# A change to a kernel

A Trainium2 kernel in Tile. Each change is traced through the code before it is run; then its result is given, and at the end why.

## The inputs

From the reference program:

~~~python
D_MODEL = 1024
BATCH = 1
SEQ = 2048
DEPTH = 1
CHUNK = 64
Q_BLOCK = 128
SB_HEADS = 16
SB_HEAD_DIM = 64
SB_WIDTH = SB_HEADS * SB_HEAD_DIM
CV_WIDTH = D_MODEL
CV_KERNEL = 31
LN_EPS = 1e-5
DEEPNORM_ALPHA = (2.0 * DEPTH) ** 0.25
DEEPNORM_BETA = (8.0 * DEPTH) ** -0.25
SPLIT_SIZES = (SB_WIDTH, SB_WIDTH, SB_WIDTH, SB_WIDTH, CV_WIDTH, CV_WIDTH, CV_WIDTH, D_MODEL, D_MODEL)
IN_WIDTH = sum(SPLIT_SIZES)
SPLIT_POINTS = tuple(int(i) for i in np.cumsum(SPLIT_SIZES)[:-1])
kernel_name = "stickbreak_conformer_gated_hybrid"
_first_inputs = setup_inputs
_narrow_inputs = setup_inputs
_drawn_inputs = setup_inputs
def setup_inputs(seed: int = 0) -> dict:
    key = jax.random.key(seed)
    ks = jax.random.split(key, 14)
    n = lambda kk, shape: jax.random.normal(kk, shape, dtype=jnp.float32)
    x = n(ks[0], (BATCH, SEQ, D_MODEL))
    ln_in_g = 1.0 + 0.02 * n(ks[1], (D_MODEL,))
    ln_in_b = 0.02 * n(ks[2], (D_MODEL,))
    w_in = n(ks[3], (DEPTH, D_MODEL, IN_WIDTH)) * D_MODEL ** -0.5
    w_sb_proj = n(ks[4], (DEPTH, SB_WIDTH, D_MODEL)) * (SB_WIDTH ** -0.5) * DEEPNORM_BETA
    conv_w = n(ks[5], (DEPTH, CV_KERNEL, CV_WIDTH)) * CV_KERNEL ** -0.5
    conv_b = 0.02 * n(ks[6], (DEPTH, CV_WIDTH))
    conv_ln_g = 1.0 + 0.02 * n(ks[7], (DEPTH, CV_WIDTH))
    conv_ln_b = 0.02 * n(ks[8], (DEPTH, CV_WIDTH))
    w_cv_proj = n(ks[9], (DEPTH, CV_WIDTH, D_MODEL)) * (CV_WIDTH ** -0.5) * DEEPNORM_BETA
    w_out = n(ks[10], (DEPTH, D_MODEL, D_MODEL)) * (D_MODEL ** -0.5) * DEEPNORM_BETA
    ln_post_g = 1.0 + 0.02 * n(ks[11], (DEPTH, D_MODEL))
    ln_post_b = 0.02 * n(ks[12], (DEPTH, D_MODEL))
    return {"x": x, "ln_in_g": ln_in_g, "ln_in_b": ln_in_b, "w_in": w_in,
            "w_sb_proj": w_sb_proj, "conv_w": conv_w, "conv_b": conv_b,
            "conv_ln_g": conv_ln_g, "conv_ln_b": conv_ln_b, "w_cv_proj": w_cv_proj,
            "w_out": w_out, "ln_post_g": ln_post_g, "ln_post_b": ln_post_b}
def setup_inputs(seed=0):
    import zlib
    import numpy as np
    out = dict(_first_inputs(seed))
    spreads = {}
    factors = {'ln_in_b': 2.759,
     'conv_b': 8.0,
     'conv_ln_g': 8.0,
     'conv_ln_b': 8.0,
     'ln_post_g': 2.829,
     'ln_post_b': 2.887}
    for name, (base, spread) in spreads.items():
        noise = np.random.default_rng([zlib.crc32(name.encode()), seed]).standard_normal(out[name].shape)
        drawn = base * np.exp(spread * noise) if base else spread * noise
        out[name] = __import__('jax').numpy.asarray(drawn.astype(out[name].dtype))
    for name, factor in factors.items():
        out[name] = (out[name] * factor).astype(out[name].dtype)
    return out
def setup_inputs(seed=0):
    out = dict(_narrow_inputs(seed))
    wider = {'conv_ln_g': 6.74, 'conv_ln_b': 7.01, 'ln_post_g': 3.18, 'ln_post_b': 3.18}
    for name, times in wider.items():
        mean = out[name].mean()
        out[name] = (mean + times * (out[name] - mean)).astype(out[name].dtype)
    return out
def setup_inputs(seed=0):
    import zlib
    import numpy as np
    out = dict(_drawn_inputs(seed))
    spreads = {}
    factors = {}
    for name, (base, spread) in spreads.items():
        noise = np.random.default_rng([zlib.crc32(name.encode()), seed]).standard_normal(out[name].shape)
        drawn = base * np.exp(spread * noise) if base else spread * noise
        out[name] = __import__('jax').numpy.asarray(drawn.astype(out[name].dtype))
    for name, factor in factors.items():
        out[name] = (out[name] * factor).astype(out[name].dtype)
    return out
~~~

## The kernel

This version passes the check below. Parts that the changes do not touch are left out, as marked.

~~~python
from contextlib import ExitStack
import concourse.bass as bass
import concourse.tile as tile
from concourse import mybir
from concourse.masks import make_identity
from concourse._compat import with_exitstack
F32 = mybir.dt.float32
F32R = mybir.dt.float32r
AF = mybir.ActivationFunctionType
ALU = mybir.AluOpType
P = 128
S = 2048
D = 1024
KB = D // P
CH = 512
NCH = S // CH
HALF = 1024
NPAIR = 8
KW = 31
EPS = 1e-5
ALPHA = 2.0 ** 0.25
QS = 0.125
# ... lines 23 to 33 stand in the diff
N1 = 2
O0 = 25
# ... lines 36 to 43 stand in the diff
COL_Q, COL_K, COL_V, COL_Z, COL_CV, COL_CG, COL_ZC, COL_GS, COL_GC = [i * D for i in range(9)]
@with_exitstack
def layer_kernel(ctx: ExitStack, tc, x, w_in, w_sb, w_cv, w_out, vecs, cw, rows, out):
    nc = tc.nc
    PS = bass.MemoryType.PSUM
    ctx.enter_context(tc.manual_schedule(engines={mybir.EngineType.PE}))
    const = ctx.enter_context(tc.tile_pool(name="const", bufs=1))
    ident = const.tile([P, P], F32, name="ident")
    make_identity(nc, ident)
    ones = const.tile([P, P], F32, name="ones")
    nc.gpsimd.memset(ones, 1.0 / D)
    vec = const.tile([P, 5, KB], F32, name="vec")
    g_in, b_in, c_b, c_g, c_lb = (vec[:, i, :] for i in range(5))
    cwt = const.tile([P, KB, KW], F32, name="cwt")
    csum = const.tile([P, KB, (KW + 1) // 2], F32, name="csum")
    def load_const():
        nc.sync.dma_start(out=vec, in_=vecs)
        nc.sync.dma_start(out=cwt, in_=cw)
        nc.vector.tensor_copy(out=csum, in_=cwt[:, :, KW - 1::-2])
# ... lines 63 to 69 stand in the diff
        return tc.dram_tile(shape, dt, name=name)
    def dma(dst, src):
        nc.sync.dma_start(out=dst.bitcast(F32) if dst.dtype == F32R else dst,
                          in_=src.bitcast(F32) if src.dtype == F32R else src)
    CM = [(c, m) for c in range(NCH) for m in range(KB)]
    asb = {(c, m): dram([P, CH], F32, f"asb{c}_{m}") for c, m in CM}
    acv = {(c, m): dram([P, CH], F32, f"acv{c}_{m}") for c, m in CM}
    mdr = {(c, m): dram([P, CH], F32, f"mdr{c}_{m}") for c, m in CM}
    pdr = {(c, m): dram([P, CH], F32, f"pdr{c}_{m}") for c, m in CM}
    qdr = {(c, m): dram([2, P, CH], F32R, f"qdr{c}_{m}") for c, m in CM}
    kdr = {(c, m): dram([2, P, CH], F32R, f"kdr{c}_{m}") for c, m in CM}
    vtd = {(c, m): dram([P, CH], F32, f"vtd{c}_{m}") for c, m in CM}
# ... lines 82 to 88 stand in the diff
        nc.scalar.activation(hi, src, AF.Copy)
        nc.vector.tensor_tensor(out=lo, in0=src, in1=hi.bitcast(F32), op=ALU.subtract)
    def negmean(mr):
        nm = sm.tile([P, 1], F32, name="nm")
        nc.gpsimd.tensor_scalar(out=nm, in0=mr[:, 0:1], scalar1=mr[:, 1:2], scalar2=-1.0, op0=ALU.mult, op1=ALU.mult)
        return nm
# ... lines 95 to 101 stand in the diff
    sm = ctx.enter_context(tc.tile_pool(name="sm", bufs=4))
    mm_p = ctx.enter_context(tc.tile_pool(name="mmp", bufs=2, space=PS))
    tp_p = ctx.enter_context(tc.tile_pool(name="tpp", bufs=2, space=PS))
    def st(dt=F32):
        return sg_p.tile([P, CH], dt, name="st", tag="st", bufs=7)
# ... lines 107 to 116 stand in the diff
        return hi, lo
    class Fill:
        def __init__(self):
            self.pieces = []
            self.blocks = []
            self.later = []
        def add(self, cost, fn):
            self.pieces.append((cost, fn))
            for e in self.later:
                e[0] -= 1
            due = [e[1] for e in self.later if e[0] <= 0]
            self.later = [e for e in self.later if e[0] > 0]
            self.pieces += due
        def delay(self, n, cost, fn):
            self.later.append([n, (cost, fn)])
        def weights(self, n):
            if n < len(self.blocks) and "w" not in self.blocks[n]:
                self.blocks[n]["w"] = load_w(*self.blocks[n]["src"])
        def parts(self, src, col, xs, use, *by):
# ... lines 136 to 138 left out
            def chunk(c, acts):
                box = {}
                def piece(g):
                    if g == 0:
                        self.weights(me)
                        box["ps"] = mm_p.tile([P, CH], F32, name="mm")
                        box["by"] = [load(c) for load in by]
                    wh, wl = b["w"]
                    xh, xl = acts()
                    for kb in (2 * g, 2 * g + 1):
                        for n, (l, r) in enumerate(((wh, xh), (wh, xl), (wl, xh))):
                            nc.tensor.matmul(box["ps"], lhsT=l[:, kb], rhs=r[kb], start=(kb == 0 and n == 0),
                                             stop=(kb == KB - 1 and n == 2))
# ... lines 152 to 155 left out
            return [chunk(c, acts) for c, acts in xs], (0, lambda: self.weights(me + 1))
        def extend(self, pieces):
            for p_ in pieces:
                self.add(*p_)
        def soon(self, items, first=1, every=1):
            for k, p_ in enumerate(items):
                self.delay(first + every * k, *p_)
        def block(self, src, col, xs, use, *by, after=None):
            chunks, nxt = self.parts(src, col, xs, use, *by)
            for n, ((c, _), p_) in enumerate(zip(xs, chunks)):
                for g, piece in enumerate(p_):
                    self.add(*piece)
                    if n == 0 and g == 1:
# ... lines 169 to 191 stand in the diff
    xt = {}
    def half(h):
# ... lines 194 to 242 stand in the diff
            split(ps, hi, lo)
# ... lines 244 to 250 stand in the diff
            nc.scalar.activation(v, ps, AF.Copy)
            dma(vtd[c, i], v)
            n = CH - 1
            nc.vector.tensor_tensor(out=vs[c][:, :n], in0=v[:, 1:], in1=v[:, :n], op=ALU.subtract)
            if c == NCH - 1:
                nc.gpsimd.tensor_scalar(out=vs[c][:, n:], in0=v[:, n:], scalar1=-1.0, scalar2=None, op0=ALU.mult)
            else:
                nc.gpsimd.tensor_tensor(out=vs[c][:, n:], in0=vnext[:, i:i + 1], in1=v[:, n:], op=ALU.subtract)
            if c:
                nc.gpsimd.tensor_copy(out=vnext[:, i:i + 1], in_=v[:, 0:1])
        def turn(c):
            tp = tpt()
            for j in range(4):
                nc.tensor.transpose(out=tp[:, j * P:(j + 1) * P], in_=vs[c][:, j * P:(j + 1) * P], identity=ident)
            for a in range(2):
                t = st(F32R)
# ... lines 267 to 273 stand in the diff
            nc.scalar.activation(s, ps, AF.Sigmoid)
            nc.vector.tensor_tensor(out=s, in0=ps, in1=s, op=ALU.mult)
            dma(gat[c, i, e], s)
        return use
    def sig_to(i, e):
        def use(c, ps):
            s = st()
            nc.scalar.activation(s, ps, AF.Sigmoid)
            dma(gat[c, i, e], s)
# ... lines 283 to 313 stand in the diff
            y0 = u0[:, :HN]
            nc.scalar.activation(y1, u1[:, :HN], AF.Identity, scale=csum[:, m, 0:1], bias=c_b[:, m:m + 1])
            yield
            def tap(dst, src, j, t, first):
                nc.vector.scalar_tensor_tensor(out=dst, in0=src[:, j:j + HN], scalar=t, in1=first, op0=ALU.mult, op1=ALU.add)
            for j in range(1, H0):
                tap(y1, u1, j, csum[:, m, j:j + 1], y1)
                yield
            nc.vector.tensor_tensor(out=d0, in0=u0[:, :n], in1=u1[:, :n], op=ALU.subtract)
            yield
            nc.vector.tensor_tensor(out=u1[:, :n - 1], in0=u0[:, 1:n], in1=u1[:, :n - 1], op=ALU.subtract)
            yield
            for j in range(H0):
# ... lines 327 to 332 stand in the diff
                ysum[h] = cv_p.tile([P, 2, HN], F32, name="ys")
            for e, y in enumerate((y0, y1)):
                dma(ydr[h, m][:, e], y)
                if m == 0:
                    nc.vector.tensor_copy(out=ysum[h][:, e], in_=y)
# ... lines 338 to 351 stand in the diff
    def conv_ln(c):
        nb = CH // P
        box = {}
        hs = slice(c % 2 * 256, c % 2 * 256 + 256)
        h = c // 2
        def copied(ps):
            dst = sg_p.tile([P, CH], F32, name="mu", bufs=1)
            nc.scalar.activation(dst, ps, AF.Copy)
            return dst
        def s2(m):
            y = st()
            dma(y.rearrange("p (e n) -> p e n", e=2), ydr[h, m][:, :, hs])
            nc.vector.tensor_tensor(out=y, in0=y, in1=box["mu"], op=ALU.subtract)
            dma(ydq[h, m][:, :, hs], y.rearrange("p (e n) -> p e n", e=2))
            nc.scalar.activation(y, y, AF.Square)
            if m == 0:
                box["sq"] = sg_p.tile([P, CH], F32, name="sum", bufs=1)
# ... lines 369 to 371 left out
        def m1():
            box["mu"] = sg_p.tile([P, CH], F32, name="mu", bufs=1)
            dma(box["mu"], mud[c])
        def m2():
            ps = mm_p.tile([P, CH], F32, name="mm")
# ... lines 377 to 382 left out
        def m3():
            ps = mm_p.tile([P, CH], F32, name="mm")
# ... lines 385 to 400 left out
        return ([m1] + wait + [(lambda m=m: s2(m)) for m in range(KB)] + wait + [m2] + wait + [m3]
# ... lines 402 to 406 left out
        sums = {}
# ... lines 408 to 416 left out
            def load():
                for c in chunks:
                    qs = slice(a * 64, a * 64 + 64)
                    qd[c] = kv.tile([P, CH], F32R, name="qd", bufs=4)
                    for e in range(2):
                        dma(qd[c][e * 64:e * 64 + 64], qdr[c, i][0][qs])
                    ql[c] = qlo[a][c % 2]
                    dma(ql[c][qs], qdr[c, i][1][qs])
                for c in ([1, 0, 2, 3] if h == 0 else [3, 2]):
                    k2[c] = kv.tile([P, CH], F32R, name="k2", bufs=8)
                    for e in range(2):
                        dma(k2[c][(a ^ e) * 64:(a ^ e) * 64 + 64], kdr[c, i][e][qs])
                    v2[c] = kv.tile([P, 4, P], F32R, name="v2", bufs=8)
                    dma(v2[c], vdr[c, i, a])
# ... lines 431 to 537 left out
        outl, np_ = [], 0
# ... lines 539 to 557 left out
        def load(m):
            hi, lo = xa_tile(acts, key)
            raw = st()
            dma(raw, src[c, m])
            split(raw, hi, lo)
        return [(0, lambda m=m: load(m)) for m in range(KB)]
    def branch(n, h):
        def gate(m):
            def load(c):
                g = sg_p.tile([P, CH], F32, name="gt", bufs=2)
                dma(g, gat[c, m, n])
                return g
            return load
        def other(m):
            def load(c):
                a = st()
                dma(a, pdr[c, m])
                return a
            return load
        def use(m):
            def use(c, ps, g, *a):
                o = st()
                nc.vector.tensor_tensor(out=o, in0=ps, in1=g, op=ALU.mult)
                for a_ in a:
                    nc.vector.tensor_tensor(out=o, in0=o, in1=a_, op=ALU.add)
                dma((mdr if a else pdr)[c, m], o)
            return use
        src, bys = (w_sb, [gate]) if n == "s" else (w_cv, [gate, other])
        return [(src, m * P, [(c, lambda c=c: acts[n, c]) for c in half(h)], use(m)) + tuple(b(m) for b in bys)
                for m in range(KB)]
    srcs = {"s": asb, "c": acv, "m": mdr}
    def run(F, blks, freed):
        F.pair(*blks[:2])
        for b in blks[2:-2]:
            F.block(*b)
# ... lines 593 to 619 stand in the diff
        pace[0] -= 1
        with tc.high_priority(offset=-800), tc.issue_after(marks[max(0, len(marks) - 1 - LAG)]):
            while slow and next(slow[0], slow) is slow:
                slow.pop(0)
    def emit_fill(to):
        while n_done[0] < min(to, len(F.pieces)):
            cost, fn = F.pieces[n_done[0]]
            fn()
# ... lines 628 to 697 stand in the diff
        pair_of = [p_ for p_, _ in steps]
        items = weave_attention([st_ for _, st_ in steps])
        work = {}
        for n, _, (cost, _) in items:
            work[pair_of[n]] = work.get(pair_of[n], 0) + cost
        seen = {}
        at_fill = 0
        for n, own, (cost, fn) in items:
            p_ = pair_of[n]
            lo, hi = spans[p_]
            k = seen.get(p_, 0)
            seen[p_] = k + cost
# ... lines 710 to 716 left out
    with ExitStack() as s2:
        cp = s2.enter_context(tc.tile_pool(name="cp", bufs=1))
        mo_p = s2.enter_context(tc.tile_pool(name="mo", bufs=4, space=PS))
# ... lines 720 to 731 left out
        for kb in range(KB):
# ... lines 733 to 747 left out
                        box["ps"] = mo_p.tile([P, CH], F32, name="mo")
# ... lines 749 to 759 left out
                        z.append(sm.tile([P, 2, 6], F32, name="bs"))
# ... lines 761 to 813 left out
    args = [nc.dram_tensor(f"in_{n}", v.shape, mybir.dt.from_np(v.dtype), kind="ExternalInput").ap() for n, v in ins.items()]
# ... lines 815 to 819 left out
~~~

## The check

Each version is built for the chip and then run in the instruction-level simulator with its race detector on. The run must end, and the outputs must be finite and agree with the reference within bounds. A version can fail by a data race, a semaphore race, a deadlock, NaN or inf, wrong values, a read of memory that it has not written, or a refusal by the build. The simulator fills memory that was never written with NaN and refuses most reads of bytes that still belong to an earlier tile. Tile gives a tile its slot at its first write; tiles of one tag take their slots in the order in which the code first writes them, while other ready work may be reordered; a deadlock over slots is found when the kernel is built.

## Change 1, to the kernel above

~~~diff
--- before.py
+++ after.py
@@ -23,11 +23,10 @@
 NBW = 4
 LEAD = 4.0
 LAG = 3
+PACES = [1.0, 0.6]
 I0 = 1
-PACE = 0.83
-NQ = 3
-RD = 15
-BG = 6
+SPLIT = 0.27
+RD = 9
 W1 = 5
 END = 14
 W0 = 3
@@ -36,8 +35,9 @@
 O1 = 5
 B0 = 62
 N0 = 3
-R0 = 21
-R1 = 3
+XB = 60
+XE = 8
+QW = 256
 QW = 256
 H0, H1 = (KW + 1) // 2, KW // 2
 HN = HALF // 2
@@ -63,7 +63,6 @@
         nc.vector.tensor_tensor(out=csum[:, :, :KW // 2], in0=csum[:, :, :KW // 2], in1=cwt[:, :, KW - 2::-2], op=ALU.add)
     mhalf = const.tile([P, 1], F32, name="mhalf")
     nc.gpsimd.memset(mhalf, -0.5)
-    halo = const.tile([P, KB, 2, H1], F32, name="halo")
     vnext = const.tile([P, NPAIR], F32, name="vnext")
     mrs = const.tile([P, S // P, 2], F32, name="mrs")
     def dram(shape, dt, name):
@@ -82,7 +81,11 @@
     vdr = {(c, m, a): dram([P, 4, P], F32R, f"vdr{c}_{m}_{a}") for c, m in CM for a in (0, 1)}
     gat = {(c, m, e): dram([P, CH], F32, f"gat{c}_{m}{e}") for c, m in CM for e in ("s", "c", "z", "b")}
     mud = {c: dram([P, CH], F32, f"mud{c}") for c in range(NCH)}
-    xdr = {(c, e): dram([P, KB, CH], F32R, f"xdr{c}_{e}") for c in (2, 3) for e in (0, 1)}
+    fdr = {c: dram([P, KB, CH], F32, f"fdr{c}") for c in range(NCH)}
+    sdr = {(o, k): dram([P, CH], F32, f"sdr{o}_{k}") for o in ("S1", "S2", "S3", "S4") for k in range(4)}
+    ysd = {h: dram([P, 2, HALF // 2], F32, f"ysd{h}") for h in (0, 1)}
+    udr = {(h, m): dram([P, 2, HALF // 2], F32, f"udr{h}_{m}") for h in (0, 1) for m in range(KB)}
+    wdr = {}
     ydr = {(h, m): dram([P, 2, HALF // 2], F32, f"ydr{h}_{m}") for h in (0, 1) for m in range(KB)}
     ydq = {(h, m): dram([P, 2, HALF // 2], F32, f"ydq{h}_{m}") for h in (0, 1) for m in range(KB)}
     def split(src, hi, lo):
@@ -95,7 +98,7 @@
     def rsqrt_eps(dst, var, n):
         nc.vector.tensor_scalar(out=dst, in0=var, scalar1=EPS, scalar2=None, op0=ALU.add)
         nc.gpsimd.tensor_tensor(out=dst, in0=dst, in1=mhalf.to_broadcast([P, n]), op=ALU.pow)
-    xa = ctx.enter_context(tc.tile_pool(name="xa", bufs=2))
+    xa = ctx.enter_context(tc.tile_pool(name="xa", bufs=4))
     wp = ctx.enter_context(tc.tile_pool(name="wp", bufs=2))
     sg_p = ctx.enter_context(tc.tile_pool(name="sg", bufs=2))
     cv_p = ctx.enter_context(tc.tile_pool(name="cv", bufs=1))
@@ -107,10 +110,13 @@
     def tpt():
         return tp_p.tile([P, CH], F32, name="tp")
     def load_w(src, col):
-        hi = wp.tile([P, KB, P], F32R, name="whi", bufs=2)
-        lo = wp.tile([P, KB, P], F32R, name="wlo", bufs=2)
+        hi, lo = (wp.tile([P, KB, P], F32R, name="w4", bufs=4) for _ in range(2))
         for g in range(2):
             ks = slice(g * 4, g * 4 + 4)
+            if (id(src), col, g) in wdr:
+                for t, e in ((hi, 0), (lo, 1)):
+                    dma(t[:, ks], wdr[id(src), col, g][:, e])
+                continue
             raw = wp.tile([P, 4, P], F32, name="wraw", bufs=2)
             nc.sync.dma_start(out=raw, in_=src[col // P][:, ks])
             split(raw, hi[:, ks], lo[:, ks])
@@ -169,23 +175,13 @@
                         self.add(*nxt)
                 if after:
                     after(self, c)
-        def pair(self, one, two, first=(), freed=((), ())):
+        def pair(self, one, two, freed=((), ())):
             (a, na), (b, nb) = self.parts(*one), self.parts(*two)
-            first = list(first)
-            if first:
-                self.extend(first[:4])
-                for g in range(4):
-                    self.extend([a[0][g], b[0][g]] + first[4 + 2 * g:6 + 2 * g])
-                    if g == 0:
-                        self.add(*na)
-                for g in range(4):
-                    self.extend([a[1][g]] + first[12 + 2 * g:14 + 2 * g])
-            else:
-                self.extend(a[0][:2] + [na] + a[0][2:])
-                self.extend(b[0][:1])
-                self.soon(freed[0])
-                self.extend(b[0][1:])
-                self.extend(a[1])
+            self.extend(a[0][:2] + [na] + a[0][2:])
+            self.extend(b[0][:1])
+            self.soon(freed[0])
+            self.extend(b[0][1:])
+            self.extend(a[1])
             self.extend(b[1][:1] + [nb])
             self.soon(freed[1])
             self.extend(b[1][1:])
@@ -194,49 +190,29 @@
         return (2 * h + 1, 2 * h)
     def xs(h):
         return [(c, lambda c=c: xt[c]) for c in half(h)]
-    def prep(c):
-        rows_ = []
-        def load(j):
-            rb = c * 4 + j
-            bs = sm.tile([P, 2, 6], F32, name="bs")
-            xr = [kv.tile([P, CH], F32, name="xr", tag="k2" if j < 2 else "v2", bufs=8) for _ in range(2)]
-            for q in range(2):
-                nc.sync.dma_start(out=xr[q], in_=x[rb * P:(rb + 1) * P, q * CH:(q + 1) * CH])
-                nc.vector.bn_stats(out=bs[:, q], in_=xr[q])
-            nc.vector.bn_aggr(out=mrs[:, rb], in_=bs)
-            rsqrt_eps(mrs[:, rb, 1:2], mrs[:, rb, 1:2], 1)
-            nm = negmean(mrs[:, rb])
-            nc.vector.tensor_scalar(out=xr[0], in0=xr[0], scalar1=mrs[:, rb, 0:1], scalar2=mrs[:, rb, 1:2],
-                                    op0=ALU.subtract, op1=ALU.mult)
-            nc.scalar.activation(xr[1], xr[1], AF.Identity, scale=mrs[:, rb, 1:2], bias=nm)
-            rows_.append(xr)
-        def turn(kb):
-            xh, xl = xa_tile(xt, c)
-            tp = tpt()
-            for j in range(4):
-                nc.tensor.transpose(out=tp[:, j * P:(j + 1) * P],
-                                    in_=rows_[j][kb // 4][:, kb % 4 * P:(kb % 4 + 1) * P], identity=ident)
-            f = st()
-            nc.scalar.activation(f, tp, AF.Identity, scale=g_in[:, kb:kb + 1], bias=b_in[:, kb:kb + 1])
-            split(f, xh, xl)
-        return [(0, lambda j=j: load(j)) for j in range(4)], [(0.44, lambda kb=kb: turn(kb)) for kb in range(KB)]
+    def normed(c, j, xr):
+        rb = c * 4 + j
+        bs = sm.tile([P, 2, 6], F32, name="bs")
+        for q in range(2):
+            nc.sync.dma_start(out=xr[q], in_=x[rb * P:(rb + 1) * P, q * CH:(q + 1) * CH])
+            nc.vector.bn_stats(out=bs[:, q], in_=xr[q])
+        nc.vector.bn_aggr(out=mrs[:, rb], in_=bs)
+        rsqrt_eps(mrs[:, rb, 1:2], mrs[:, rb, 1:2], 1)
+        nm = negmean(mrs[:, rb])
+        nc.vector.tensor_scalar(out=xr[0], in0=xr[0], scalar1=mrs[:, rb, 0:1], scalar2=mrs[:, rb, 1:2],
+                                op0=ALU.subtract, op1=ALU.mult)
+        nc.scalar.activation(xr[1], xr[1], AF.Identity, scale=mrs[:, rb, 1:2], bias=nm)
+        return xr
+    XOPS = ("A11", "A12", "SX", "A22")
+    turned = [0]
     def xa_tile(to, key):
-        t = [xa.tile([P, CH], F32R, name=n, bufs=2 * KB) for n in ("xh", "xl")]
+        o = XOPS[turned[0] // 4 % 4]
+        turned[0] += 1
+        t = [xa.tile([P, CH], F32R, name=o + e) for e in "hl"]
         hi, lo = to.setdefault(key, ([], []))
         hi.append(t[0])
         lo.append(t[1])
         return t
-    def spill(c):
-        def store(kb, e):
-            dma(xdr[c, e][:, kb], xt[c][e][kb])
-        return [(0, lambda kb=kb, e=e: store(kb, e)) for kb in range(KB) for e in range(2)]
-    def reprep(c):
-        def load(kb):
-            if kb == 0:
-                xt.pop(c)
-            for e, t in enumerate(xa_tile(xt, c)):
-                dma(t, xdr[c, e][:, kb])
-        return [(0, lambda kb=kb: load(kb)) for kb in range(KB)]
     def use_qk(dr, i):
         def use(c, ps):
             hi, lo = st(F32R), st(F32R)
@@ -244,7 +220,7 @@
             dma(dr[c, i][0], hi)
             dma(dr[c, i][1], lo)
         return use
-    def block_v(F, i, h):
+    def v_parts(i):
         vs = {}
         def use(c, ps):
             v, vs[c] = st(), st()
@@ -267,7 +243,10 @@
                 tv = t.rearrange("p (b e d) -> p b e d", b=4, e=2)
                 split(tp.rearrange("p (b e d) -> p b e d", b=4, e=2)[:, :, a], tv[:, :, a], tv[:, :, 1 - a])
                 dma(vdr[c, i, a], tv.rearrange("p b e d -> p b (e d)"))
-        F.block(w_in, COL_V + i * P, xs(h), use, after=lambda F, c: F.delay(3, 0.44, lambda: turn(c)))
+        return use, lambda F, c: F.delay(3, 0.44, lambda: turn(c))
+    def block_v(F, i, h):
+        use, after = v_parts(i)
+        F.block(w_in, COL_V + i * P, xs(h), use, after=after)
     def silu_to(i, e):
         def use(c, ps):
             s = st()
@@ -283,31 +262,53 @@
         return use
     def even_odd(t):
         return t.rearrange("p (e n) -> p n e", e=2)
-    def block_u(F, m, h):
-        sg = {}
+    def gated(m, h):
+        val, gate = {}, {}
+        def put(c):
+            if c not in val or c not in gate:
+                return
+            u = st()
+            nc.vector.tensor_tensor(out=even_odd(u), in0=val.pop(c), in1=gate.pop(c), op=ALU.mult)
+            q = c % 2 * 256
+            dma(udr[h, m][:, :, q:q + 256], u.rearrange("p (e n) -> p e n", e=2))
+            if c == 2 * h:
+                slow.append(conv(m, h))
+        def use_v(c, ps):
+            val[c] = ps
+            put(c)
         def use_g(c, ps):
-            sg[c] = sg_p.tile([P, CH], F32, name="gt", bufs=2)
-            nc.scalar.activation(sg[c], ps, AF.Sigmoid)
-        def use_v(c, ps):
-            if c == 2 * h + 1:
-                u = sg["u"] = cv_p.tile([P, 2, HN + H0], F32, name="cu", bufs=2)
-                if h == 1:
-                    nc.gpsimd.memset(u[:, :, HN:HN + H1], 0.0)
-                else:
-                    nc.gpsimd.tensor_copy(out=u[:, :, HN:HN + H1], in_=halo[:, m])
-            q = c % 2 * 256
-            nc.vector.tensor_tensor(out=sg["u"][:, :, q:q + 256].rearrange("p e n -> p n e"), in0=ps, in1=sg[c], op=ALU.mult)
-            if c == 2:
-                nc.gpsimd.tensor_copy(out=halo[:, m], in_=sg["u"][:, :, :H1])
-            if c == 2 * h:
-                slow.append(conv(m, h, sg["u"]))
-        F.block(w_in, COL_CG + m * P, xs(h), use_g)
-        F.block(w_in, COL_CV + m * P, xs(h), use_v)
+            nc.scalar.activation(ps, ps, AF.Sigmoid)
+            gate[c] = ps
+            put(c)
+        return use_v, use_g
     ysum = {}
     convs = []
-    def conv(m, h, u):
+    us = {}
+    def load_u(m, h):
+        u = us[m, h] = cv_p.tile([P, 2, HN + H0], F32, name="cu", bufs=2)
+        dma(u[:, :, :HN], udr[h, m])
+        if h == 1:
+            nc.gpsimd.memset(u[:, :, HN:HN + H1], 0.0)
+        else:
+            dma(u[:, :, HN:HN + H1], udr[1, m][:, :, :H1])
+    def load_next():
+        if len(slow) > 1:
+            nxt = keys[slow[1]]
+            if nxt not in us:
+                load_u(*nxt)
+    keys = {}
+    def conv(m, h):
+        g = conv_steps(m, h)
+        keys[g] = (m, h)
+        return g
+    def conv_steps(m, h):
         n = HN + H1
         def run():
+            if (m, h) not in us:
+                load_u(m, h)
+                yield
+                yield
+            u = us[m, h]
             d0 = cv_p.tile([P, n], F32, name="cd")
             y1 = cv_p.tile([P, HN], F32, name="cy")
             u0, u1 = u[:, 0], u[:, 1]
@@ -327,6 +328,7 @@
                 tap(y0, d0, j, cwt[:, m, KW - 1 - 2 * j:KW - 2 * j], y0 if j else y1)
                 yield
             for j in range(H1):
+                load_next()
                 tap(y1, u1, j, cwt[:, m, KW - 2 - 2 * j:KW - 1 - 2 * j], y1)
                 yield
             if m == 0:
@@ -338,14 +340,17 @@
                 else:
                     nc.vector.tensor_tensor(out=ysum[h][:, e], in0=ysum[h][:, e], in1=y, op=ALU.add)
                 yield
+            if m == KB - 1:
+                dma(ysd[h], ysum[h])
             convs.append((h, m))
         return run()
     def conv_mean(h):
         def mean(c):
             while len(convs) < (2 - h) * KB:
                 slow_step(True)
-            ps, mu = mm_p.tile([P, CH], F32, name="mm"), st()
-            nc.tensor.matmul(ps, lhsT=ones, rhs=ysum[h][:, :, c % 2 * 256:c % 2 * 256 + 256], start=True, stop=True)
+            ps, mu, ys = mm_p.tile([P, CH], F32, name="mm"), st(), st()
+            dma(ys.rearrange("p (e n) -> p e n", e=2), ysd[h][:, :, c % 2 * 256:c % 2 * 256 + 256])
+            nc.tensor.matmul(ps, lhsT=ones, rhs=ys, start=True, stop=True)
             nc.scalar.activation(mu, ps, AF.Copy)
             dma(mud[c], mu)
         return [lambda c=c: mean(c) for c in half(h)]
@@ -593,27 +598,319 @@
         F.pair(*blks[-2:], freed=freed)
     def loads(n, h):
         return [load_acts((n, c), srcs[n], c) for c in half(h)]
-    def fill_qkv(F, h, i, first=None):
-        one = (w_in, COL_K + i * P, xs(h), use_qk(kdr, i))
-        two = (w_in, COL_Q + i * P, xs(h), use_qk(qdr, i))
-        if first is not None:
-            F.pair(one, two, first)
-        else:
-            F.block(*one)
-            F.block(*two)
+    def fill_qkv(F, h, i):
+        F.block(w_in, COL_K + i * P, xs(h), use_qk(kdr, i))
+        F.block(w_in, COL_Q + i * P, xs(h), use_qk(qdr, i))
         block_v(F, i, h)
-        F.delay(9 if h or i else RD, 0, lambda: ready.__setitem__((h, i), True))
+        F.delay(RD, 0, lambda: ready.__setitem__((h, i), True))
+    def first_phase(F, x2, w1, ps_p):
+        XOP = ("A11", "A12", "S1", "S2", "S4", "S3", "A22")
+        P1, P2, P5, P6, P3, P7, P4 = range(7)
+        xo = {}
+        count = {"w": 0, "r": 0, "g": 0}
+        def x_op(op, f):
+            pool, tag = (x2, op) if op in ("S2", "S3", "S4") else (xa, "SX" if op == "S1" else op)
+            t = [pool.tile([P, CH], F32R, name=tag + e) for e in "hl"]
+            xo.setdefault(op, []).append(t)
+            split(f, *t)
+        def add(dst, a, b, op):
+            nc.vector.tensor_tensor(out=dst, in0=a, in1=b, op=op)
+        def sums(f11, f12, f21, f22, use):
+            s1, s2 = st(), st()
+            add(s1, f21, f22, ALU.add)
+            use("S1", s1)
+            add(s2, s1, f11, ALU.subtract)
+            use("S2", s2)
+            add(f12, f12, s2, ALU.subtract)
+            use("S4", f12)
+            add(f11, f11, f21, ALU.subtract)
+            use("S3", f11)
+        def first_rows():
+            xr = {}
+            n = [0]
+            def rows(c, j):
+                if n[0] < 5:
+                    t = w1.tile([P, D], F32, name="xr", tag="w4x", bufs=5)
+                elif n[0] < 7:
+                    t = cv_p.tile([P, 2 * (HN + H0)], F32, name="xr", tag="cu", bufs=2)
+                else:
+                    t = cv_p.tile([P, D], F32, name="xr", tag="ys")
+                n[0] += 1
+                xr.setdefault(c, []).append(normed(c, j, [t[:, :CH], t[:, CH:D]]))
+            def turn(c, kb):
+                tp = tpt()
+                for j in range(4):
+                    nc.tensor.transpose(out=tp[:, j * P:(j + 1) * P],
+                                        in_=xr[c][j][kb // 4][:, kb % 4 * P:(kb % 4 + 1) * P], identity=ident)
+                f = st()
+                nc.scalar.activation(f, tp, AF.Identity, scale=g_in[:, kb:kb + 1], bias=b_in[:, kb:kb + 1])
+                return f
+            def both(kb):
+                f22 = turn(2, kb + 4)
+                f21 = turn(2, kb)
+                f11, f12 = turn(3, kb), turn(3, kb + 4)
+                sums(f11, f12, f21, f22, x_op)
+                x_op("A22", f22)
+            one = [(0.44, lambda kb=kb: x_op("A11" if kb < 4 else "A12", turn(3, kb))) for kb in range(KB)]
+            two = [(0.44, lambda kb=kb: both(kb)) for kb in range(4)]
+            return rows, one, two
+        def later_rows():
+            got = {}
+            def load(c, j):
+                got[c, j] = normed(c, j, [sg_p.tile([P, CH], F32, name=n, bufs=1) for n in ("mu", "sum")])
+            def turn(c, j):
+                for q, xr in enumerate(got.pop((c, j))):
+                    tp, f = tpt(), st()
+                    for k in range(4):
+                        ks = slice(k * P, (k + 1) * P)
+                        kb = q * 4 + k
+                        nc.tensor.transpose(out=tp[:, ks], in_=xr[:, ks], identity=ident)
+                    for k in range(4):
+                        ks = slice(k * P, (k + 1) * P)
+                        kb = q * 4 + k
+                        nc.scalar.activation(f[:, ks], tp[:, ks], AF.Identity, scale=g_in[:, kb:kb + 1], bias=b_in[:, kb:kb + 1])
+                    dma(fdr[c][:, q * 4:q * 4 + 4, j * P:(j + 1) * P], f.rearrange("p (k r) -> p k r", k=4))
+            def later_sums(k):
+                f = [st() for _ in range(4)]
+                for t, (c, kb) in zip(f, ((1, k), (1, k + 4), (0, k), (0, k + 4))):
+                    dma(t, fdr[c][:, kb])
+                sums(*f, lambda op, t: dma(sdr[op, k], t))
+            at = XB
+            for c in (1, 0):
+                for j in range(4):
+                    F.delay(at, 0, lambda c=c, j=j: load(c, j))
+                    F.delay(at + XE, 0.9, lambda c=c, j=j: turn(c, j))
+                    at += 2 * XE
+            for k in range(4):
+                F.delay(at + k * XE, 0, lambda k=k: later_sums(k))
+        def swap(op):
+            def one(k):
+                if k == 0:
+                    xo[op] = []
+                f = st()
+                dma(f, {"A11": fdr[1][:, k], "A12": fdr[1][:, k + 4], "A22": fdr[0][:, k + 4]}[op] if op[0] == "A" else sdr[op, k])
+                x_op(op, f)
+            return [(0, lambda k=k: one(k)) for k in range(4)]
+        def raw_tile():
+            n = count["r"] % 8
+            count["r"] += 1
+            return wp.tile([P, 4, P], F32, name="wraw", bufs=2) if n < 2 else w1.tile([P, 4, P], F32, name="wrx", bufs=6)
+        def op_tile():
+            n = count["w"] % 9
+            count["w"] += 1
+            return wp.tile([P, 2, 4, P], F32R, name="w4", bufs=4) if n < 4 else w1.tile([P, 2, 4, P], F32R, name="w4x", bufs=5)
+        def raws(g):
+            if "kept" in g:
+                return
+            r = g["r"] = {}
+            for q, (b, k) in {"11": (0, 0), "21": (0, 1), "12": (1, 0), "22": (1, 1)}.items():
+                r[q] = raw_tile()
+                nc.sync.dma_start(out=r[q], in_=w_in[g["cols"][b] // P][:, k * 4:k * 4 + 4])
+        def w_op(g, p):
+            t = op_tile()
+            g.setdefault("w", {})[p] = t
+            if "kept" in g:
+                dma(t, g["kept"][p])
+                return
+            r = g["r"]
+            def diff(a, b):
+                d = raw_tile()
+                add(d, r[a], r[b], ALU.subtract)
+                return d
+            if p == P5:
+                r["t1"] = diff("12", "11")
+            elif p == P6:
+                r["t2"] = diff("22", "t1")
+            elif p == P7:
+                r["t3"] = diff("22", "12")
+            elif p == P4:
+                r["t4"] = diff("21", "t2")
+            src = r[{P1: "11", P2: "21", P5: "t1", P6: "t2", P3: "22", P7: "t3", P4: "t4"}[p]]
+            nc.scalar.activation(t[:, 0], src, AF.Copy)
+            low(t, src)
+            if g["keep"] and (g["keep"] == "all" or p in (P1, P2, P3)):
+                d = dram([P, 2, 4, P], F32R, f"wdr{g['cols'][0]}_{p}")
+                dma(d, t)
+                if g["keep"] == "all":
+                    g["to"][p] = d
+                else:
+                    wdr[id(w_in), g["cols"][p == P3], int(p != P1)] = d
+        def low(t, src):
+            nc.scalar.activation(t[:, 1], t[:, 0].bitcast(F32), AF.Copy, scale=-1.0)
+            nc.gpsimd.dma_start(out=t[:, 1], in_=src.bitcast(F32R), accum_op=ALU.add)
+        def prod(g, p, part, bank, start=False):
+            xs_, wt = xo[XOP[p]], g["w"][p]
+            for kb in (2 * part, 2 * part + 1):
+                for n, (e, a) in enumerate(((0, 0), (0, 1), (1, 0))):
+                    nc.tensor.matmul(bank, lhsT=wt[:, e, kb], rhs=xs_[kb][a], start=start and kb == 0 and n == 0,
+                                     stop=kb == 3 and n == 2, skip_group_check=True)
+        def pieces(g, nxt):
+            c1, c0 = half(g["h"])
+            use1, use2 = g["uses"]
+            box = {}
+            def soon(fn):
+                with tc.high_priority(offset=500):
+                    fn()
+            def p1(part):
+                if part == 0:
+                    box["a"] = mm_p.tile([P, CH], F32, name="mm")
+                prod(g, P1, part, box["a"], True)
+                if part:
+                    box["b"] = ps_p.tile([P, CH], F32, name="pb", bufs=2)
+                    if count["g"] < 2:
+                        nc.tensor.matmul(box["b"], lhsT=g["w"][P1][:, 0, 0], rhs=xo["A11"][0][0], start=True, stop=True)
+                    count["g"] += 1
+                    soon(lambda: nc.scalar.activation(box["b"], box["a"], AF.Copy))
+            def p2(part):
+                prod(g, P2, part, box["a"])
+                if part:
+                    soon(lambda: use1(c1, box["a"]))
+            def p5(part):
+                if part == 0:
+                    box["p"] = ps_p.tile([P, CH], F32, name="pp", bufs=2)
+                prod(g, P5, part, box["p"], True)
+                if part:
+                    box["p5"] = sg_p.tile([P, CH], F32, name="gt", bufs=2)
+                    soon(lambda: nc.scalar.activation(box["p5"], box["p"], AF.Copy))
+            def p6(part):
+                prod(g, P6, part, box["b"])
+                if part:
+                    box["u2"] = st()
+                    soon(lambda: nc.scalar.activation(box["u2"], box["b"], AF.Copy))
+            def p3(part):
+                prod(g, P3, part, box["p"])
+                if part:
+                    soon(lambda: (add(box["u2"], box["p"], box["u2"], ALU.add), use2(c1, box["u2"])))
+            def p7(part):
+                prod(g, P7, part, box["b"])
+                if part:
+                    soon(lambda: (add(box["p5"], box["b"], box["p5"], ALU.add), use2(c0, box["p5"])))
+            def p4(part):
+                prod(g, P4, part, box["b"])
+                if part:
+                    soon(lambda: use1(c0, box["b"]))
+            def two(fn):
+                return [(1.3, lambda: fn(0)), (1.3, lambda: fn(1))]
+            return {p: two(f) for p, f in ((P1, p1), (P2, p2), (P5, p5), (P6, p6), (P3, p3), (P7, p7), (P4, p4))}
+        blocks = {"z": (COL_Z, "b"), "c": (COL_ZC, "z"), "g": (COL_GS, "s"), "h": (COL_GC, "c")}
+        kept = {}
+        def group(h, e, m):
+            g = {"h": h, "after": [None, None]}
+            if e == "u":
+                g["cols"] = COL_CV + m * P, COL_CG + m * P
+                g["uses"] = gated(m, h)
+            else:
+                i = 2 * m, 2 * m + 1
+                base = {"k": COL_K, "q": COL_Q, "v": COL_V}.get(e) if e in "kqv" else blocks[e][0]
+                g["cols"] = tuple(base + n * P for n in i)
+                if e == "v":
+                    g["uses"], g["after"] = zip(*(v_parts(n) for n in i))
+                elif e in "kq":
+                    g["uses"] = [use_qk(kdr if e == "k" else qdr, n) for n in i]
+                else:
+                    g["uses"] = [(silu_to if e in "zc" else sig_to)(n, blocks[e][1]) for n in i]
+            if h == 0:
+                g["kept"] = kept[e, m]
+            else:
+                g["keep"] = "some" if e in "kqvz" else "all"
+                g["to"] = kept.setdefault((e, m), {})
+            return g
+        def order(h):
+            us_ = [("u", m) for m in range(KB)]
+            rest = [(e, m) for m in range(4) for e in ("kqvzcgh" if h else "cgh")]
+            out_ = []
+            for n, u in enumerate(us_):
+                out_.append(u)
+                out_ += rest[len(rest) * n // 8:len(rest) * (n + 1) // 8]
+            return out_
+        groups = [group(1, *o) for o in order(1)] + [group(0, *o) for o in order(0)]
+        rows, one, two = first_rows()
+        for j in range(4):
+            F.add(0, lambda j=j: rows(3, j))
+        F.add(0, load_const)
+        F.add(0, lambda: raws(groups[0]))
+        for p in range(4):
+            F.add(0, lambda p=p: w_op(groups[0], p))
+        for j in range(4):
+            F.add(0, lambda j=j: rows(2, j))
+        F.extend(one)
+        later_rows()
+        prev, prev_g = None, None
+        for n, g in enumerate(groups):
+            nxt = groups[n + 1] if n + 1 < len(groups) else None
+            last = nxt is None or nxt["h"] != g["h"]
+            first = n == 0
+            pc = pieces(g, nxt)
+            if nxt:
+                F.add(0, lambda nxt=nxt: raws(nxt))
+            def emit(p, extra=()):
+                extra = list(extra)
+                for q in pc[p]:
+                    F.add(*q)
+                    if extra:
+                        F.extend([extra.pop(0)])
+                F.extend(extra)
+                if first and p < 3:
+                    for q in (4 + p,):
+                        F.add(0, lambda q=q: w_op(groups[0], q))
+                if last and p != P4 and nxt is not None:
+                    F.extend(swap(XOP[p]))
+            emit(P1, two[:2] if first else ())
+            if prev is not None:
+                for q in prev[P4]:
+                    F.add(*q)
+                if prev_g["after"][0]:
+                    prev_g["after"][0](F, half(prev_g["h"])[1])
+                if prev_g["h"] != g["h"]:
+                    F.extend(swap("A22"))
+            if nxt:
+                for p in (0, 1, 2):
+                    F.add(0, lambda nxt=nxt, p=p: w_op(nxt, p))
+            def w_next(p):
+                if nxt:
+                    F.add(0, lambda nxt=nxt: w_op(nxt, p))
+            emit(P2, two[2:] if first else ())
+            if g["after"][0]:
+                g["after"][0](F, c1_of(g))
+            w_next(3)
+            emit(P5)
+            w_next(4)
+            emit(P6)
+            w_next(5)
+            emit(P3)
+            if g["after"][1]:
+                g["after"][1](F, c1_of(g))
+            w_next(6)
+            emit(P7)
+            if g["after"][1]:
+                g["after"][1](F, half(g["h"])[1])
+            prev, prev_g = pc, g
+        for q in prev[P4]:
+            F.add(*q)
+        def plain(k):
+            f = st()
+            dma(f, fdr[0][:, k])
+            t = [xa.tile([P, CH], F32R, name="SX" + e) for e in "hl"]
+            xo.setdefault("A21", []).append(t)
+            split(f, *t)
+        def to_plain():
+            for c, ops in ((1, ("A11", "A12")), (0, ("A21", "A22"))):
+                xt[c] = tuple([t[e] for o in ops for t in xo[o]] for e in range(2))
+        F.extend([(0, lambda k=k: plain(k)) for k in range(4)] + [(0, to_plain)])
+    def c1_of(g):
+        return half(g["h"])[0]
     ready = {}
     slow = []
     F = Fill()
     n_done = [0]
     marks = []
     pace = [0]
+    phase = [0]
     def newest():
         return next((i for i in reversed(nc.cur_bb.bb.instructions) if i.engine == mybir.EngineType.DVE), None)
     def slow_step(now=False):
         marks.append(newest())
-        pace[0] += PACE
+        pace[0] += PACES[phase[0]]
         if not now and (not slow or pace[0] < 1):
             pace[0] = min(pace[0], 1.0)
             return
@@ -628,70 +925,44 @@
             n_done[0] += 1
             if cost > 1:
                 slow_step()
+    with ExitStack() as s1:
+        x2 = s1.enter_context(tc.tile_pool(name="x2", bufs=4))
+        w1 = s1.enter_context(tc.tile_pool(name="w1", bufs=6))
+        ps_p = s1.enter_context(tc.tile_pool(name="psp", bufs=2, space=PS))
+        first_phase(F, x2, w1, ps_p)
+        assert not F.later
+        emit_fill(len(F.pieces))
+    F = Fill()
+    n_done[0] = 0
+    phase[0] = 1
     with ExitStack() as s2:
         kv = s2.enter_context(tc.tile_pool(name="kv", bufs=2))
         at = s2.enter_context(tc.tile_pool(name="at", bufs=2))
         lg_p = s2.enter_context(tc.tile_pool(name="lgp", bufs=2, space=PS))
         pv_p = s2.enter_context(tc.tile_pool(name="pvp", bufs=2, space=PS))
         head = attention(at, kv, lg_p, pv_p)
-        blocks = {"z": (COL_Z, "b"), "c": (COL_ZC, "z"), "g": (COL_GS, "s"), "h": (COL_GC, "c")}
-        def args(h, e, m):
-            col, dst = blocks[e]
-            return w_in, col + m * P, xs(h), (silu_to if e in "zc" else sig_to)(m, dst)
-        def other(h, e, m):
-            if e == "u":
-                block_u(F, m, h)
-            else:
-                F.block(*args(h, e, m))
-        def both(a, b):
-            return a[0] + b[0], lambda: (a[1](), b[1]())
+        def gate_z(m):
+            return w_in, COL_Z + m * P, xs(0), silu_to(m, "b")
+        for i in range(NPAIR):
+            ready[1, i] = True
+        norm = conv_mean(1) + conv_ln(3) + conv_ln(2)
+        for i in range(NPAIR):
+            fill_qkv(F, 0, i)
+            if i < NPAIR - 2:
+                F.block(*gate_z(i))
+            for q in range(10):
+                if norm and i >= I0:
+                    F.delay(1 + 3 * q, 0.1, norm.pop(0))
+        F.pair(gate_z(NPAIR - 2), gate_z(NPAIR - 1), freed=loads("s", 1))
+        F.soon([(0.1, it) for it in norm], 1, 2)
+        run(F, branch("s", 1), loads("c", 1))
+        F.soon([(0.1, it) for it in conv_mean(0) + conv_ln(1) + conv_ln(0)], N0, N1)
+        run(F, branch("c", 1), loads("s", 0))
+        end = len(F.pieces) - END
         steps, spans = [], []
-        norm = conv_mean(1) + conv_ln(3) + conv_ln(2)
-        preps = {c: prep(c) for c in range(NCH)}
-        for h in (1, 0):
-            (rows1, turn1), (rows0, turn0) = preps[2 * h + 1], preps[2 * h]
-            if h:
-                F.extend(rows1)
-                F.add(0, load_const)
-                F.add(0, lambda: [F.weights(n) for n in (0, 1)])
-                fill_qkv(F, h, 0, turn1[:4] + [both(*p_) for p_ in zip(turn1[4:], rows0)] + turn0)
-            else:
-                fill_qkv(F, h, 0, ())
-            if h:
-                F.soon(spill(3) + spill(2), 12, 6)
-            begin = len(F.pieces) + (6 if h else BG)
-            if spans:
-                spans.append((spans[-1][1], begin))
-            others = [(e, m) for m in range(KB) for e in ("uch" if h else "ucgh")]
-            for i in range(NPAIR):
-                last = i == NPAIR - 1
-                if last:
-                    tail = [args(h, *others.pop()), args(h, *others.pop())]
-                    if h:
-                        F.soon(preps[1][0], 2, 3)
-                        F.soon(preps[0][0], R0, R1)
-                other(h, "z", i)
-                if not last:
-                    fill_qkv(F, h, i + 1)
-                for _ in range(3 if h else 4):
-                    if not others:
-                        break
-                    other(h, *others.pop(0))
-                    if h == 0 and i >= I0:
-                        for q in range(NQ):
-                            if norm:
-                                F.delay(1 + 2 * q, 0.1, norm.pop(0))
-                if last:
-                    F.pair(*tail, freed=(preps[1][1], preps[0][1]) if h else (reprep(3), reprep(2)))
-            end = len(F.pieces)
-            if h == 0:
-                run(F, [args(1, "g", m) for m in range(KB)], loads("s", 1))
-                F.soon([(0.1, it) for it in conv_mean(0) + conv_ln(1) + conv_ln(0)], N0, N1)
-                run(F, branch("s", 1), loads("c", 1))
-                run(F, branch("c", 1), loads("s", 0))
-                end = len(F.pieces) - END
-            np_ = NPAIR - 1 if h else NPAIR
-            spans += [(begin + (end - begin) * i // np_, begin + (end - begin) * (i + 1) // np_) for i in range(np_)]
+        mid = int(end * SPLIT)
+        for h, lo, hi in ((1, 0, mid), (0, mid, end)):
+            spans += [(lo + (hi - lo) * i // NPAIR, lo + (hi - lo) * (i + 1) // NPAIR) for i in range(NPAIR)]
             for i in range(NPAIR):
                 for a in range(2):
                     steps += [((0 if h else NPAIR) + i, st_) for st_ in head(i, a, h)]
~~~

### Trace

1. Hunks in order.
 - Constants: `PACES`, `SPLIT`, `RD = 9`, `XB`, `XE`; `halo` goes.
 - DRAM: `xdr` goes; `fdr`, `sdr`, `ysd`, `udr`, `wdr` come.
 - `xa` becomes tags A11, A12, SX, A22 (h and l), 4 buffers each.
 - `load_w`: one tag `w4`, 4 buffers, may read `wdr`.
 - `pair` loses `first`; `prep`, `spill`, `reprep` give way to `normed`.
 - `block_v` is split into `v_parts`; `block_u` becomes `gated`; conv reads `udr`; `conv_mean` reads `ysd`.
 - `first_phase`: pools `x2`, `w1`, PSUM `psp` (`pb`, `pp`), seven products per 2x2 group.
 - The main section runs phase 1, then attention with `fill_qkv(F, 0, i)`.

2. Is the seven-product algebra right? `a` = P1+P2. `b` = P1 copy + P6, then P7, then P4. `p` = P5, then +P3. `s1`=21+22, `s2`=s1-11, S4=12-s2, S3=11-21. t1=12-11, t2=22-t1, t3=22-12, t4=21-t2. Then C12 = U2+P5+P3, C22 = U2+P7+P5, C21 = U2+P7+A22·t4. `XOP` indexes agree with P1..P4. It closes.

3. `box["b"]` is seeded by ScalarE and accumulated with `start=False`. The Trainium skill (PSUM page) states that ScalarE writes leave the written-bits alone. For `count["g"] < 2` a full-bank `start=True` matmul sets the bits. Group 1's `b` is first written before group 0's P4, so the two live in different slots and both banks are covered. The seed is added to.

4. Does `put` multiply two PSUM tensors? The skill says a second PSUM input reads as zeros. `use1` gets `box["a"]` or `box["b"]` (PSUM); `use2` gets `u2` (st) or `p5` (gt), both SBUF. One PSUM input each time.

5. PSUM banks: mm 2, tp 2, pb 2, pp 2 = 8. Later lg 2 and pv 2 replace psp. It fits.

6. SBUF in phase 1, bytes per partition: xa 65536, x2 49152, w1 20480+12288, wp 16384+4096, sg 14336+4096+4096, cv 8448+2112+2048+4096, const about 2880, sm about 512. Sum about 210560 against about 212800. It fits, as far as the printed tiles go.

7. Moved reads. `udr[h,m]` is written by both chunks before `slow.append` at `c == 2 * h`; h=0's halo reads `udr[1,m][:, :, :15]`, written in the first half. `ysd[h]` is written at m = 7, and `conv_mean` drains convs first. `sdr` and `fdr` come from delays of about 60 to 212 pieces, while the first half is some 36 groups of about 20 pieces. `wdr` covers (cols0,0), (cols0,1), (cols1,1); the missing (cols1,0) is loaded raw. `low` uses an accumulating DMA on gpsimd, the queue the skill requires. These close.

8. `st`, 7 slots: does `later_sums` starve beside `u2`? f×4 and s1 make 5; `f22` is last read by s1 and frees for s2. With `u2` and one `vs` it is 7. It closes.

9. Raw tiles: `n = count["r"] % 8`; n<2 gives `wraw` (2 slots), else `wrx` (6). Each group takes 4 raws and 4 differences. Steady groups run all their `w_op`s before the next `raws`. Group 0 does not: its `w_op` 4, 5, 6 come from `emit`, after `raws(groups[1])`. Counted in emission order:
 - `raws(g0)`: 0 "11" wraw, 1 "21" wraw, 2 "12" and 3 "22" wrx.
 - `w_op(g0, 0..3)`: 4 t1, 5 t2, both wrx.
 - `raws(g1)`: 6 "11'", 7 "21'" wrx (all 6 wrx handed out); 8 "12'" and 9 "22'" wraw.
 - after P1: `w_op(g0,4)`, no tile; `w_op(g1,0..2)`: 10 t1' wrx.
 - after P2: `w_op(g0,5)`: 11 t3 wrx.
 - `w_next(3)`: `w_op(g1,3)`: 12 t2' wrx.
 - after P5: `w_op(g0,6)`: 13 t4 wrx.

10. Do the wrx slots alone suffice? t1' takes t1's slot, released once t2 and P5's low part are done. t3 takes "11'", released after `w_op(g1,0)` and t1'. "12" then goes after t3, for t2'. No shortage by itself. The first three op tiles of g1 wait in `w4x` for the five `xr` row tiles, released after `two[3]`, whose transposes are PE work depending on none of these. That wait ends.

11. The wraw slots: "12'" takes "11"'s slot, released after t1 and `w_op(g0,0)`. "22'" needs the other slot, held by group 0's "21". The readers of "21" are `w_op(g0,1)` and `r["t4"] = diff("21", "t2")`, the latter in `w_op(g0,6)`. "12'" is itself held for t3'. So the DMA of "22'" cannot get a slot before t4 has run.

12. Can t4 run first? t4 is a `wrx` tile, and t2' is a `wrx` tile that the code writes earlier (12 against 13). Tiles of one tag are first written in code order, so t4's write follows t2'. t2' is `diff("22", "t1")` of group 1 and reads "22'". The chain is t2' → "22'" loaded → wraw slot → release of "21" → t4 → behind t2'. That is a cycle.

13. Is the emission order as counted? `emit(P2, two[2:] ...)` adds `w_op(groups[0], 4 + 1)`; then `w_next(3)`; then `emit(P5)` adds `w_op(groups[0], 4 + 2)`, index 6 = P4. So t2' does precede t4. `priority` does not alter it. `load_w`, another `wraw` user, is not called in phase 1.

14. Rest, briefly. Attention reads of `gat[c, i, "b"]` for pairs 6 and 7 of the second half come well after `F.pair(gate_z...)` by the piece counts. `xa_tile` rotates A11, A12, SX, A22, matching xt[1] then xt[0]. The pool and `ready` lines of attention are left out.

15. Weighing: the arithmetic, banks and DRAM hand-overs hold. The one fault is the cycle between the `wraw` and `wrx` tags in the first group, caused by group 0's late `w_op`s and present on every schedule that keeps tag order. It would be met when the kernel is built, before any value is compared. If slot order within a tag were looser, t4 could go ahead and the version would likely pass. The forecast is a slot deadlock.

Verdict before the run: it deadlocks (chance of passing: 35 in 100).

### Result

The version deadlocked.

~~~text
DeadlockException: Deadlock detected!
Tile wraw_834 (needed by I-835, InstDMACopy from kernel.py::708) is waiting for a slot of tag 'wraw' (without tag= or offset=, a tile's tag is its name) of pool 'wp' (bufs=2); all of that tag's slots are held by wraw_654, wraw_832.
Tile mu_1647 (needed by I-1650, InstDMACopy from kernel.py::197) is waiting for a slot of tag 'mu' (without tag= or offset=, a tile's tag is its name) of pool 'sg' (bufs=1); all of that tag's slots are held by mu_1473.
Tile sum_1648 (needed by I-1652, InstDMACopy from kernel.py::197) is waiting for a slot of tag 'sum' (without tag= or offset=, a tile's tag is its name) of pool 'sg' (bufs=1); all of that tag's slots are held by sum_1474.
If the tiles on a line above must be live at the same time, raise bufs= for their tag or give some of them another tag.
  line 1087, in kernel: with tile.TileContext(nc) as tc:
~~~

## Trying a fix

Step 12 found this cycle: `wraw_834` fits "22'", `wraw_654` group 0's "21" and `wraw_832` "12'". The `mu_1647` and `sum_1648` lines likely follow, their holders needing stalled transposes. Group 0's late `w_op` calls must precede `raws(groups[1])`, yet follow all row tiles sharing `w4x`.

~~~diff
--- before.py
+++ after.py
@@ -834,4 +834,6 @@
         for j in range(4):
             F.add(0, lambda j=j: rows(2, j))
+        for p in range(4, 7):
+            F.add(0, lambda p=p: w_op(groups[0], p))
         F.extend(one)
         later_rows()
@@ -851,7 +853,4 @@
                         F.extend([extra.pop(0)])
                 F.extend(extra)
-                if first and p < 3:
-                    for q in (4 + p,):
-                        F.add(0, lambda q=q: w_op(groups[0], q))
                 if last and p != P4 and nxt is not None:
                     F.extend(swap(XOP[p]))
~~~

Group 0 now takes raw tiles 0 to 7 before group 1, as in steady groups, so t4 never queues behind t2'. Its last three op tiles wait in `w4x` for row tiles, which transposes independent of them release. Later op tiles reuse slots of their tag whose products precede them in code. No space is added. The remaining risk is a second fault hidden by the build refusal, in left-out lines or the attention hand-over. Chance of passing: 66 in 100.

The patched version passed the check.

The pass confirms that writing group 0's three late op tiles before `raws(groups[1])` removes the cycle, and no second fault appeared; the patched version was not run on a chip. The patch cures the fault and keeps all seven products. Of group 1's raw tiles, "12'" and "22'" now follow t3 and t4 in tag `wrx`, and "21'" takes the slot of "21" once t4 has read it. The word "must" above is too strict: this cycle needs only that t4 be first written before t2', and placing all three calls before `raws(groups[1])` is one way to get that. The sentence on later op tiles holds from op tile 9 on; op tiles 7 and 8, group 1's first two, also follow row tiles in `w4x`. The two hunks were tested only together.

## Why change 1 failed

The deciding rule, from the stated check, is that tiles of one tag are first written in the order in which the code writes them. Two tags filled from one counter can therefore wait on each other, although each has enough slots alone.

Before the change, `load_w` was the printed user of `wraw`: each raw tile was read by the `split` right after its load, so no reader of it was queued behind a later tile.

On a chip. The build stops while the instructions are being ordered, so no program exists and nothing reaches a chip.

The trace in hindsight. Steps 9 to 13 decided it, and their count and cycle hold: recounted, the tile counts 0 to 13 and both tag assignments agree with the code. Step 9's "Each group takes 4 raws and 4 differences" is true of the first half's groups only; those of the second half have `kept` and take no raw tile, which does not touch the cycle. The trace did not name the `mu` and `sum` waits; that they only followed is borne out, since the patched version passes with those lines unchanged. Step 6's sum of about 210560 bytes also recounts correctly for the printed tiles. The doubt left in step 15, whether slot order within a tag is looser, is settled by the deadlock. Steps 2 to 4, 7 and 8 concern lines outside the patch, and the pass bears out their conclusions in the simulator. Step 14 rested on left-out attention lines and a piece estimate.

To carry over. Where a counter deals tiles to two tags in rotation and the first trip of a pipelined loop issues its operations later than the steady trips, count the tiles of that trip: check that no next-trip load needs a slot held by a tile with a reader whose own output is queued, by tag order, behind a tile that needs that load.
